# A change to a kernel

A Trainium2 kernel in raw Bass. Each change is traced through the code before it is run; then its result is given, and at the end why.

## The inputs

From the reference program:

~~~python
D_MODEL = 1024
BATCH = 1
SEQ = 256
DEPTH = 2
HEAD_DIM = 64
ROT_DIM = HEAD_DIM // 4
ROPE_THETA = 500000.0
EPS = 1e-6
NEG = -1e30
FORCE_SCORE = 1e9
Q_BLOCK = 128
DSA_HEADS = 8
DSA_WIDTH = DSA_HEADS * HEAD_DIM
DSA_KV_RANK = 128
IDX_HEADS = 4
IDX_DIM = 64
DSA_TOPK_MAX = 256
POOL_GROUPS = 4
POOL_WINDOWS = (2, 4, 8, 16)
POOL_WIDTH = 512
POOL_GDIM = POOL_WIDTH // POOL_GROUPS
NSA_HEADS = 8
NSA_KV_HEADS = 2
NSA_REP = NSA_HEADS // NSA_KV_HEADS
NSA_WIDTH = NSA_HEADS * HEAD_DIM
NSA_KV_COLS = 2 * NSA_KV_HEADS * HEAD_DIM
CMP_LEN = 32
CMP_STRIDE = 16
CMP_HIDDEN = 128
SEL_BLOCK = 64
SEL_N = 8
WINDOW = 256
D_FF = 2816
IN_SPLITS = (
    DSA_WIDTH,
    DSA_KV_RANK,
    IDX_HEADS * IDX_DIM,
    IDX_DIM,
    IDX_HEADS,
    POOL_WIDTH,
    NSA_WIDTH,
    NSA_KV_COLS,
    NSA_KV_COLS,
    NSA_KV_COLS,
    NSA_HEADS * 3,
    3 * D_MODEL,
)
N_IN = sum(IN_SPLITS)
kernel_name = "hybrid_dsa_pool_nsa_macaron"
_drawn_inputs = setup_inputs
def setup_inputs(seed: int = 0) -> dict:
    key = jax.random.key(seed)
    ks = jax.random.split(key, 32)
    def nrm(k, shape, scale):
        return jax.random.normal(k, shape, jnp.float32) * scale
    def gain(k, shape):
        return 1.0 + 0.05 * jax.random.normal(k, shape, jnp.float32)
    L, D, F = DEPTH, D_MODEL, D_FF
    start = jax.random.randint(ks[1], (BATCH, 1), 0, 1024)
    positions = (start + jnp.arange(SEQ, dtype=jnp.int32)[None, :]).astype(jnp.int32)
    return {
        "x": nrm(ks[0], (BATCH, SEQ, D), 1.0),
        "positions": positions,
        "ffn1_norm": gain(ks[2], (L, D)),
        "ffn1_gate": nrm(ks[3], (L, D, F), D ** -0.5),
        "ffn1_up": nrm(ks[4], (L, D, F), D ** -0.5),
        "ffn1_down": nrm(ks[5], (L, F, D), F ** -0.5),
        "mix_norm": gain(ks[6], (L, D)),
        "w_in": nrm(ks[7], (L, D, N_IN), D ** -0.5),
        "dsa_kv_norm": gain(ks[8], (L, DSA_KV_RANK)),
        "dsa_w_ukv": nrm(ks[9], (L, DSA_KV_RANK, 2 * HEAD_DIM), DSA_KV_RANK ** -0.5),
        "pool_w": nrm(ks[10], (L, POOL_GROUPS, POOL_GDIM, POOL_GDIM), POOL_GDIM ** -0.5),
        "pool_scale": gain(ks[11], (L, POOL_WIDTH)),
        "nsa_cmp_pos": nrm(ks[12], (L, 2, CMP_LEN, HEAD_DIM), 0.02),
        "nsa_cmp_w1": nrm(ks[13], (L, 2, CMP_LEN * HEAD_DIM, CMP_HIDDEN), (CMP_LEN * HEAD_DIM) ** -0.5),
        "nsa_cmp_w2": nrm(ks[14], (L, 2, CMP_HIDDEN, HEAD_DIM), CMP_HIDDEN ** -0.5),
        "proj_a": nrm(ks[15], (L, DSA_WIDTH, D), DSA_WIDTH ** -0.5),
        "proj_b": nrm(ks[16], (L, POOL_WIDTH, D), POOL_WIDTH ** -0.5),
        "proj_c": nrm(ks[17], (L, NSA_WIDTH, D), NSA_WIDTH ** -0.5),
        "w_out": nrm(ks[18], (L, D, D), D ** -0.5),
        "ffn2_norm": gain(ks[19], (L, D)),
        "ffn2_gate": nrm(ks[20], (L, D, F), D ** -0.5),
        "ffn2_up": nrm(ks[21], (L, D, F), D ** -0.5),
        "ffn2_down": nrm(ks[22], (L, F, D), F ** -0.5),
        "final_norm": gain(ks[23], (D,)),
    }
def setup_inputs(seed=0):
    import zlib
    import numpy as np
    out = dict(_drawn_inputs(seed))
    spreads = {}
    factors = {'dsa_kv_norm': 4.217, 'nsa_cmp_pos': 8.0}
    for name, (base, spread) in spreads.items():
        noise = np.random.default_rng([zlib.crc32(name.encode()), seed]).standard_normal(out[name].shape)
        drawn = base * np.exp(spread * noise) if base else spread * noise
        out[name] = __import__('jax').numpy.asarray(drawn.astype(out[name].dtype))
    for name, factor in factors.items():
        out[name] = (out[name] * factor).astype(out[name].dtype)
    return out
~~~

## The kernel

This version passes the check below. Parts that the changes do not touch are left out, as marked.

~~~python
import math
from contextlib import ExitStack
import numpy as np
import concourse.bass as bass
from concourse import mybir
F32 = mybir.dt.float32
F32R = mybir.dt.float32r
I32 = mybir.dt.int32
ALU = mybir.AluOpType
ACT = mybir.ActivationFunctionType
AX = mybir.AxisListType
P = 128
L, S, D, F = 2, 256, 1024, 2816
TOKS = S // P
KT = D // P
HD, HALF_ROT = 64, 8
EPS = 1e-6
NEG = -1e30
TAKEN = -3e38
THETA = 500000.0
TOPK = min(256, S // 4)
N_CMP = (S - 32) // 16 + 1
WINDOWS = (2, 4, 8, 16)
UNIT = 2048
RING = 3
CREDIT = RING
PARTS = 2
PART = UNIT // PARTS
FCH = 256
FI = F // FCH
FFN_UNITS = 3 * FI
MIX_UNITS = 33
LAYER_UNITS = 2 * FFN_UNITS + MIX_UNITS
assert FFN_UNITS % RING == 0 and MIX_UNITS % RING == 0
PAD_UNITS = RING
C_CKV, C_IK, C_IW, C_GATE = 0, 128, 192, 196
C_S = 220
C_IQ, C_KVC, C_KVS, C_KVW, C_QN, C_QD, C_U = 220, 476, 732, 988, 1244, 1756, 2268
ZC = 2780
Z_CHUNKS = 6
CHUNKS = 12
W_G1, W_GM, W_G2, W_KVG, W_PSC, W_POS = 0, 8, 16, 24, 25, 29
W_UKV, W_POOL, W_W2 = 61, 189, 701
W_SMALL = 829
W1C = 2 * 16 * P
K_ID, K_FREQ = 0, 128
KC_FIRST = K_FREQ + HALF_ROT
K_CB, K_CMPB, K_VALID, K_BAND = (KC_FIRST + o for o in (0, 256, 288, 290))
BAND0 = P + max(WINDOWS)
BANDC = BAND0 + P
KC = K_BAND + len(WINDOWS) * BANDC
BATCHES = (
    [("sel", qt, g) for qt in range(2) for g in range(2)]
    + [("win", qt, g) for qt in range(2) for g in range(2)]
    + [("cmp", qt, 0) for qt in range(2)]
    + [("dsa", qt, g) for qt in range(2) for g in range(2)]
)
NB = len(BATCHES)
LEAD = 2
WARM_UP = 16
def keys_of(b):
    kind, qt, _ = BATCHES[b]
    return N_CMP if kind == "cmp" else P * (qt + 1)
def heads_of(b):
    return 8 if BATCHES[b][0] == "cmp" else 4
def turns_of(b):
    kind, qt, _ = BATCHES[b]
    if kind == "cmp":
        return [[(h, 0) for h in range(4)], [(h, 0) for h in range(4, 8)]]
    blocks = [(h, kb) for h in range(4) for kb in range(qt + 1)]
    return [blocks[i : i + 4] for i in range(0, len(blocks), 4)]
def turn_names(b):
    return [f"p{b}_{j}" for j in range(len(turns_of(b)))]
def turn_order():
    names = ["ckv", "kv", "ik", "iq", "kd", "kvc", "ksw", "qn0", "qn1", "hid", "qd0", "qd1", "gelt", "cmpo"]
    names += turn_names(0)
    extra = {0: ["band0"], 1: ["band1"], 2: ["yb0"], 3: ["yb1"]}
    for k in range(12):
        names += turn_names(k + 1) + extra.get(k, [])
    names += ["yc0", "yc1"] + turn_names(13) + ["ya0", "ya1", "mg0", "mg1", "mg2", "mg3"]
    return names
TURNS = turn_order()
TURN_AT = {n: i for i, n in enumerate(TURNS)}
PER_BANK = [len(TURNS[0::2]), len(TURNS[1::2])]
def trunk(nc, x_in, pos_in, stream, small_in, w1_in, const_in, final_in, out):
    ctx = ExitStack()
    with ctx:
        def sb(name, shape, dt=F32):
            return ctx.enter_context(nc.sbuf_tensor(name, shape, dt))
        def sem(name):
            return ctx.enter_context(nc.semaphore(name))
        raw = [sb(f"raw{i}", [P, UNIT]) for i in range(RING)]
        whi = [sb(f"whi{i}", [P, UNIT], F32R) for i in range(RING)]
        wlo = [sb(f"wlo{i}", [P, UNIT], F32R) for i in range(RING)]
        x = sb("x", [P, TOKS, D])
        xhi = sb("xhi", [P, KT, S], F32R)
        xlo = sb("xlo", [P, KT, S], F32R)
        z = sb("z", [P, TOKS, ZC])
        gates = sb("gates", [P, TOKS, 3 * D])
        gain = z[:, 0, 0:D]
        w1 = gates[:, :, :].rearrange("p t c -> p (t c)")[:, 0:W1C].rearrange("p (y k h) -> p y k h", y=2, k=16)
        ybhi = sb("ybhi", [P, 4, S], F32R)
        yblo = sb("yblo", [P, 4, S], F32R)
        small = sb("small", [P, W_SMALL])
        const = sb("const", [P, KC])
        ident = const[:, K_ID : K_ID + P]
        shared_q = sb("shared_q", [P, 2048])
        qnT = shared_q[:, 0:1024].rearrange("p (a t) -> p a t", a=4)
        qdT = shared_q[:, 1024:2048].rearrange("p (a t) -> p a t", a=4)
        h = shared_q[:, 0:512].rearrange("p (t c) -> p t c", t=TOKS)
        tg = shared_q[:, 512:1024].rearrange("p (t c) -> p t c", t=TOKS)
        hThi = [ybhi[:, 0:2, :], ybhi[:, 2:4, :]]
        hTlo = [yblo[:, 0:2, :], yblo[:, 2:4, :]]
        ikd = sb("ikd", [P, TOKS, 2, HD])
        kd = sb("kd", [P, TOKS, 2, HD])
        iqT = sb("iqT", [P, 2, S])
        oacc = iqT[:, :, :].rearrange("p a t -> p (a t)")
        ikT = sb("ikT", [P, S])
        kdT = sb("kdT", [P, S])
        kswT = sb("kswT", [P, 2, S])
        zkv = sb("zkv", [P, TOKS, P])
        ckvT = sb("ckvT", [P, S])
        kvcT = sb("kvcT", [P, 4, S])
        pooledT = kvcT
        sm = sb("sm", [P, 1024])
        probs = sb("probs", [P, 1024])
        pT = sb("pT", [P, 8, P])
        y = sb("y", [P, TOKS, 2, 512])
        work = sb("work", [P, TOKS, S])
        top8 = sb("top8", [P, TOKS, 8])
        trig = sb("trig", [P, 2, TOKS, 16])
        cos16, sin16 = trig[:, 0], trig[:, 1]
        rot = sb("rot", [P, 2, TOKS, 8, 16])
        stat = sb("stat", [P, 64])
        ss, ms, msh, rs, t0, t1, rs_half, rs_sq = (stat[:, 2 * i : 2 * i + 2] for i in range(8))
        sskv, kms, kmsh, rkv, kt0, kt1 = (stat[:, 16 + 2 * i : 18 + 2 * i] for i in range(6))
        unread = stat[:, 28:29]
        posf = stat[:, 30:32]
        negmax = stat[:, 32:40]
        rowmax = stat[:, 40:48]
        sums = [stat[:, 48 + 8 * i : 56 + 8 * i] for i in range(2)]
        sig = sb("sig", [P, TOKS, 24])
        fac = sb("fac", [P, 8])
        windows = sm[:, 0 : 2 * 16 * 2 * N_CMP].rearrange("p (y k g n) -> p y k g n", y=2, k=16, g=2)
        ROWS = 2 * N_CMP
        hid_v, hid_t = oacc[0:ROWS, 0:256], oacc[0:ROWS, 256:512]
        gelT = oacc[:, 0 : 2 * ROWS].rearrange("p (y n) -> p y n", y=2)
        kcT = sb("kcT", [P, 16])
        vc = ikd[:, 0, :, :]
        posi = sb("posi", [P, TOKS], I32)
        ang = rot[:, 0, :, :, :].rearrange("p t h d -> p (t h d)")[:, 0 : 5 * 16].rearrange("p (s t f) -> p s t f", s=5, t=TOKS)
        def bank(name):
            return ctx.enter_context(nc.psum_tensor(name, [P, 512], F32))
        G = [bank("G0"), bank("G1")]
        T = [bank("T0"), bank("T1")]
        SC = [bank("SC0"), bank("SC1")]
        O = [bank("O0"), bank("O1")]
        ACC = [[SC[0], SC[1]], [O[0], O[1]]]
        raw_in = [sem(f"raw_in{i}") for i in range(RING)]
        hi_done = sem("hi_done")
        lo_done = sem("lo_done")
        unit_used = sem("unit_used")
        x_in_sem = [sem(f"x_in_sem{i}") for i in range(TOKS)]
        first_const_in_sem = sem("first_const_in_sem")
        const_in_sem = sem("const_in_sem")
        pos_in_sem = sem("pos_in_sem")
        small_in_sem = sem("small_in_sem")
        w1_in_sem = sem("w1_in_sem")
        final_in_sem = sem("final_in_sem")
        x_up = sem("x_up")
        xt_filled = sem("xt_filled")
        xhi_done = sem("xhi_done")
        xlo_done = sem("xlo_done")
        squares_done = sem("squares_done")
        rstd_done = sem("rstd_done")
        gu_filled = sem("gu_filled")
        tanh_done = sem("tanh_done")
        h_done = sem("h_done")
        ht_filled = sem("ht_filled")
        ht_hi_done = sem("ht_hi_done")
        ht_lo_done = sem("ht_lo_done")
        acc_done = sem("acc_done")
        g_filled = sem("g_filled")
        gz_drained = sem("gz_drained")
        gp_drained = sem("gp_drained")
        t_filled = sem("t_filled")
        t_drained = [sem("t_drained0"), sem("t_drained1")]
        t_hi_done = sem("t_hi_done")
        s_filled = sem("s_filled")
        s_drained = sem("s_drained")
        index_summed = sem("index_summed")
        o_filled = sem("o_filled")
        o_drained = sem("o_drained")
        negmax_done = sem("negmax_done")
        exp_done = sem("exp_done")
        roped = sem("roped")
        kv_squares = sem("kv_squares")
        gate_tanh = sem("gate_tanh")
        shifted = sem("shifted")
        windows_done = sem("windows_done")
        gelu_inner = sem("gelu_inner")
        gelu_tanh = sem("gelu_tanh")
        gelu_done = sem("gelu_done")
        y_done = sem("y_done")
        merged_done = sem("merged_done")
        out_ready = sem("out_ready")
        out_sent = sem("out_sent")
        dve_step = sem("dve_step")
        pool_step = sem("pool_step")
        block = ctx.enter_context(nc.Block())
        class Steps:
            def __init__(self, eng, s):
                self.eng, self.s, self.n = eng, s, 0
            def restart(self):
                self.eng.sem_clear(self.s)
                self.n = 0
            def then(self, ins, between=None):
                ins.then_inc(self.s, 1)
                self.n += 1
                if between:
                    between()
                self.eng.wait_ge(self.s, self.n)
# ... lines 223 to 234 left out
        def turn_bank(name):
            return T[TURN_AT[name] % 2]
        def mark_drained(ins, name):
            ins.then_inc(t_drained[TURN_AT[name] % 2], 1)
# ... lines 239 to 291 left out
        def _(pool):
# ... lines 293 to 299 left out
            def rope(cols, heads, last):
# ... lines 301 to 307 left out
                o = pool.tensor_tensor(v[:, :, :, 0:16], a, b, ALU.add)
# ... lines 309 to 321 left out
            then(pool.tensor_scalar(turns, a0, float(np.float32(1 / (2 * np.pi))), magic, ALU.mult, ALU.add))
            then(pool.tensor_scalar(turns, turns, -magic, None, ALU.add))
            then(pool.tensor_scalar(a2, turns, 1.0 / 4096, magic, ALU.mult, ALU.add))
            then(pool.tensor_scalar(a2, a2, -magic, 4096.0, ALU.add, ALU.mult))
            then(pool.tensor_tensor(a3, turns, a2, ALU.subtract))
            rest = 2 * np.pi
            for bits in (9, 21, 33, 45):
                part = np.floor(rest * 2.0**bits) / 2.0**bits
                rest -= part
                for src in (a2, a3):
                    then(pool.tensor_scalar(sq, src, -float(part), None, ALU.mult))
                    then(pool.tensor_tensor(a0, a0, sq, ALU.add))
            then(pool.tensor_scalar(a0, a0, 0.5, None, ALU.mult))
            then(pool.tensor_tensor(sq, a0, a0, ALU.mult))
            for series, start in ((a1, 1), (a2, 0)):
                n = start + 14
                then(pool.tensor_scalar(series, sq, series_term(n), series_term(n - 2), ALU.mult, ALU.add))
                for k in range(n - 4, start - 1, -2):
                    then(pool.tensor_tensor(series, series, sq, ALU.mult))
                    then(pool.tensor_scalar(series, series, series_term(k), None, ALU.add))
# ... lines 342 to 344 left out
            for i in range(2):
                pool.tensor_scalar(cos16[:, :, 8 * i : 8 * i + 8], a3, -2.0, 1.0, ALU.mult, ALU.add)
            pool.tensor_scalar(sin16[:, :, 0:8], a2, -2.0, None, ALU.mult)
            then(pool.tensor_scalar(sin16[:, :, 8:16], a2, 2.0, None, ALU.mult))
            with pool.Fori(0, L) as l:
# ... lines 350 to 372 left out
                for gg in range(4):
                    y_, g = gg // 2, gg % 2
                    for ko in range(2):
# ... lines 376 to 378 left out
                        posn = small[:, W_POS + 16 * y_ + 8 * ko : W_POS + 16 * y_ + 8 * ko + 8]
                        ins = pool.tensor_tensor(
                            windows[:, y_, k, g, :], tokens, posn.unsqueeze(2).to_broadcast([P, 8, N_CMP]), ALU.add)
# ... lines 382 to 387 left out
        def _(act):
# ... lines 389 to 481 left out
            def mixer(l):
# ... lines 483 to 497 left out
                def drain(name, dst, src, **kw):
                    act.wait_ge(t_filled, filled(l, name))
                    mark_drained(act.activation(dst, src, kw.pop("func", ACT.Copy), **kw), name)
# ... lines 501 to 524 left out
                def drain_probs(b):
# ... lines 526 to 528 left out
                    for j, name in enumerate(turn_names(b)):
                        n = len(turns_of(b)[j])
                        drain(
                            name, pT[0:rows, 4 * j : 4 * j + n, :].rearrange("p b q -> p (b q)"),
                            turn_bank(name)[0:rows, 0 : n * P],
                        )
                def split_y(name, dst, ks):
                    tok = int(name[-1]) if name[:2] in ("yc", "ya") else MERGED_ORDER[int(name[-1])][0]
                    act.wait_ge(t_filled, filled(l, name))
                    act.activation(
                        dst[:, ks : ks + 4, tok * P : (tok + 1) * P],
                        turn_bank(name)[:, :].rearrange("p (k t) -> p k t", k=4), ACT.Copy,
# ... lines 541 to 556 left out
                drain("ckv", ckvT[:, :], turn_bank("ckv")[:, 0:S], scale=small[:, W_KVG : W_KVG + 1])
                split(l, at, 5)
                drain_z(4)
                drain("ik", ikT[:, :], turn_bank("ik")[:, 0:S])
                split(l, at, 6)
                drain_z(5)
                drain("iq", iqT[:, :, :].rearrange("p a t -> p (a t)"), turn_bank("iq")[:, :])
                split(l, at, 7)
                drain_z(6)
                drain("kd", kdT[:, :], turn_bank("kd")[:, 0:S])
                kvc = turn_bank("kvc")[:, :].rearrange("p (y t) -> p y t", y=2)
# ... lines 568 to 571 left out
                act.dma_start(kvcT[HD:P, :, 0 : S - 1], kvcT[0:HD, :, 1:S]).then_inc(shifted, 16)
# ... lines 573 to 575 left out
                drain("ksw", kswT[:, :, :].rearrange("p a t -> p (a t)"), turn_bank("ksw")[:, :])
# ... lines 577 to 579 left out
                for j in range(2):
                    drain(
                        f"qn{j}", qnT[:, 2 * j : 2 * j + 2, :].rearrange("p a t -> p (a t)"),
                        turn_bank(f"qn{j}")[:, :],
# ... lines 584 to 587 left out
                act.activation(hid_t, hid_t, ACT.Tanh, scale=0.7978845608028654).then_inc(gelu_tanh, 1)
                split(l, at, 11)
                drain_z(10)
                for j in range(2):
                    drain(
                        f"qd{j}", qdT[:, 2 * j : 2 * j + 2, :].rearrange("p a t -> p (a t)"),
                        turn_bank(f"qd{j}")[:, :],
                    )
                drain("gelt", gelT.rearrange("p y n -> p (y n)"), turn_bank("gelt")[:, 0 : 2 * ROWS])
# ... lines 597 to 600 left out
                act.activation(kcT[:, 0:N_CMP], turn_bank("cmpo")[:, 0:N_CMP], ACT.Copy, scale=0.5)
                drain(
                    "cmpo", vc[0:N_CMP, :, :].rearrange("p g d -> p (g d)"), turn_bank("cmpo")[0:N_CMP, 64:192],
# ... lines 604 to 608 left out
                for k in range(12):
# ... lines 610 to 616 left out
                    if k < 2:
                        drain(
                            f"band{k}", pooledT[:, 2 * k : 2 * k + 2, :].rearrange("p g t -> p (g t)"),
                            turn_bank(f"band{k}")[:, :],
                        )
                    elif k < 4:
                        name = f"yb{k - 2}"
                        act.wait_ge(t_filled, filled(l, name))
                        for g in range(2):
                            gg = 2 * (k - 2) + g
                            ins = act.activation(
                                ybhi[:, gg, :], turn_bank(name)[:, g * S : (g + 1) * S], ACT.Copy,
# ... lines 629 to 669 left out
        def _(dve):
# ... lines 671 to 686 left out
            def rsqrt(sumsq, m, mh, r, a, b, n, between=None):
                def then(ins):
                    steps.then(ins, between)
                then(dve.tensor_scalar(m, sumsq, 1.0 / n, EPS, ALU.mult, ALU.add))
                dve.tensor_scalar(r.bitcast(I32), m.bitcast(I32), -0.5, float(0x5F3759DF), ALU.mult, ALU.add)
                then(dve.tensor_scalar(mh, m, -0.5, None, ALU.mult))
                for _ in range(3):
                    then(dve.tensor_tensor(a, r, r, ALU.mult))
                    then(dve.tensor_tensor(b, a, mh, ALU.mult))
                    then(dve.scalar_tensor_tensor(r, b, 1.5, r, ALU.add, ALU.mult))
# ... lines 697 to 724 left out
            def ffn(l, occ):
# ... lines 726 to 732 left out
                def swiglu(g, tok, chain):
                    dve.wait_ge(tanh_done, g * 2 + tok + 1)
                    chain(dve.scalar_tensor_tensor(h[:, tok, :], tg[:, tok, :], 1.0, G[tok][:, 0:FCH], ALU.add, ALU.mult))
# ... lines 736 to 744 left out
                def x_update(tok):
# ... lines 746 to 749 left out
                    for half in range(2):
                        sl = slice(half * 512, half * 512 + 512)
                        dve.scalar_tensor_tensor(
                            x[:, tok, sl], ACC[tok][half][:, :], 0.25, x[:, tok, sl], ALU.mult, ALU.add
# ... lines 754 to 789 left out
            def mixer(l):
                at = FFN_UNITS
                then = steps.then
                def index_scores(qt):
# ... lines 794 to 796 left out
                    for hh in range(4):
# ... lines 798 to 801 left out
                        else:
                            ins = dve.scalar_tensor_tensor(w, r, iw, w, ALU.mult, ALU.add)
# ... lines 804 to 808 left out
                    then(dve.tensor_tensor(w, w, const[:, K_CB + S - n : K_CB + S], ALU.add))
# ... lines 810 to 817 left out
                def selection_bias():
# ... lines 819 to 822 left out
                    for qt in range(2):
                        n = P * (qt + 1)
                        w = work[:, qt, 0:n]
                        ins = dve.tensor_tensor(w, w, const[:, K_CB + S - n : K_CB + S], ALU.min)
                    then(ins)
                def mask_and_max(b):
# ... lines 829 to 835 left out
                    else:
                        bias = const[:, K_CB + S - n : K_CB + S]
# ... lines 838 to 841 left out
                    for hh in range(nh):
                        ins = dve.tensor_tensor_reduce(
                            sm[:, hh * w : hh * w + n], SC[hh % 2][:, (hh // 2) * n : (hh // 2 + 1) * n], bias,
                            1.0, -3.4e38, ALU.add, ALU.max, rowmax[:, hh : hh + 1],
# ... lines 846 to 849 left out
                def drain_o(b):
                    kind, qt, g = BATCHES[b]
                    nh = heads_of(b)
                    f = fac[:, 0:nh]
                    dve.wait_ge(exp_done, l * NB + b + 1)
                    then(dve.reciprocal(f, sums[b % 2][:, 0:nh]))
                    if kind != "dsa":
                        j = ("cmp", "sel", "win").index(kind)
                        gate = sig[:, qt, 8 * j + 4 * g : 8 * j + 4 * g + nh]
                        if kind == "cmp":
                            then(dve.scalar_tensor_tensor(
                                f, f, const[:, K_VALID + qt : K_VALID + qt + 1], gate, ALU.mult, ALU.mult))
                        else:
                            then(dve.tensor_tensor(f, f, gate, ALU.mult))
                    dve.wait_ge(o_filled, l * NB + b + 1)
                    src = O[b % 2][:, 0 : nh * HD].rearrange("p (h d) -> p h d", d=HD)
                    fb = f.unsqueeze(2).to_broadcast([P, nh, HD])
                    branch = 0 if kind == "dsa" else 1
                    dst = y[:, qt, branch, 256 * g : 256 * g + nh * HD].rearrange("p (h d) -> p h d", d=HD)
                    if kind in ("dsa", "sel"):
                        dve.tensor_tensor(dst, src, fb, ALU.mult).then_inc(o_drained, 1)
                    else:
                        tmp = oacc[:, 0 : nh * HD].rearrange("p (h d) -> p h d", d=HD)
                        dve.tensor_tensor(tmp, src, fb, ALU.mult).then_inc(o_drained, 1)
                        dve.wait_ge(o_drained, l * NB + b + 1)
                        ins = dve.tensor_tensor(dst, dst, tmp, ALU.add)
                        if kind == "cmp":
                            ins.then_inc(y_done, 1)
                        else:
                            then(ins)
                def split_y(name, n_hi, dst_hi, dst_lo, ks):
                    tok = int(name[-1]) if name[:2] in ("yc", "ya") else MERGED_ORDER[int(name[-1])][0]
                    dve.wait_ge(t_hi_done, l * 10 + n_hi)
                    sl = slice(tok * P, (tok + 1) * P)
                    mark_drained(dve.tensor_tensor(
                        dst_lo[:, ks : ks + 4, sl], turn_bank(name)[:, :].rearrange("p (k t) -> p k t", k=4),
                        dst_hi[:, ks : ks + 4, sl].bitcast(F32), ALU.subtract), name)
                def gated(b_, branch, half, tok):
                    f = 24 + 4 * b_ + 2 * half + tok
                    wait_g(dve, l, f)
                    if b_ == 0 and half == 0:
                        dve.wait_ge(gz_drained, l * 24 + 24)
                    own = gates[:, tok, branch * D + half * 512 : branch * D + half * 512 + 512]
                    total = gates[:, tok, D + half * 512 : D + half * 512 + 512]
                    dve.scalar_tensor_tensor(own, own, 1.0, G[tok][:, :], ALU.add, ALU.mult).then_inc(gp_drained, 1)
                    dve.wait_ge(gp_drained, l * 12 + f - 24 + 1)
                    if b_:
                        ins = dve.tensor_tensor(total, total, own, ALU.add)
                        if b_ == 2:
                            ins.then_inc(merged_done, 1)
                        else:
                            then(ins)
                dve.wait_ge(gate_tanh, l + 1)
                then(dve.tensor_scalar(sig[:, :, :], sig[:, :, :], 0.5, 0.5, ALU.mult, ALU.add))
                dve.wait_ge(kv_squares, l * 2 + 2)
                rsqrt(sskv, kms, kmsh, rkv, kt0, kt1, P)
                split(l, at, 3)
                split(l, at, 4)
                split(l, at, 5)
                dve.wait_ge(t_filled, filled(l, "kv"))
                for tok in range(TOKS):
                    ins = dve.tensor_scalar(
                        zkv[:, tok, :], turn_bank("kv")[:, tok * P : (tok + 1) * P], rkv[:, tok : tok + 1], None, ALU.mult
                    )
                mark_drained(ins, "kv")
                split(l, at, 6)
                split(l, at, 7)
                dve.wait_ge(const_in_sem, 16)
                index_scores(0)
                split(l, at, 8)
                index_scores(1)
                split(l, at, 9)
                split(l, at, 10)
                dve.wait_ge(t_filled, filled(l, "hid"))
                mark_drained(dve.tensor_copy(hid_v, turn_bank("hid")[0:ROWS, 0:256]), "hid")
                wait_drained(dve, l, "hid")
                then(dve.tensor_tensor(hid_t, hid_v, hid_v, ALU.mult))
                then(dve.tensor_scalar(hid_t, hid_t, 0.044715, 1.0, ALU.mult, ALU.add))
                dve.tensor_tensor(hid_t, hid_t, hid_v, ALU.mult).then_inc(gelu_inner, 1)
                split(l, at, 11)
                dve.wait_ge(gelu_tanh, l + 1)
                dve.scalar_tensor_tensor(hid_t, hid_t, 1.0, hid_v, ALU.add, ALU.mult).then_inc(gelu_done, 1)
                mask_and_max(0)
                split(l, at, 12)
                mask_and_max(1)
                split(l, at, 13)
                for k in range(12):
                    c, tok = Z_CHUNKS + k // 2, k % 2
                    if tok:
                        split(l, at, 2 * c + 2)
                    drain_o(k)
                    if k == 8:
                        selection_bias()
                    if k + LEAD < NB:
                        mask_and_max(k + LEAD)
                    if k < 8:
                        topk_round()
                    if 2 <= k < 4:
                        name = f"yb{k - 2}"
                        dve.wait_ge(t_hi_done, l * 10 + k - 1)
                        for g in range(2):
                            gg = 2 * (k - 2) + g
                            ins = dve.scalar_tensor_tensor(
                                yblo[:, gg, :], turn_bank(name)[:, g * S : (g + 1) * S],
                                small[:, W_PSC + gg : W_PSC + gg + 1], ybhi[:, gg, :].bitcast(F32),
                                ALU.mult, ALU.subtract)
                        mark_drained(ins, name)
                    if tok:
                        split(l, at, 2 * c + 3)
                for j in range(2):
                    split_y(f"yc{j}", 3 + j, xhi, xlo, 0)
                gated(0, 1, 0, 0)
                gated(0, 1, 0, 1)
                split(l, at, 26)
                drain_o(12)
                gated(0, 1, 1, 0)
                gated(0, 1, 1, 1)
                split(l, at, 27)
                drain_o(13)
                gated(1, 2, 0, 0)
                gated(1, 2, 0, 1)
                split(l, at, 28)
                for j in range(2):
                    split_y(f"ya{j}", 5 + j, xhi, xlo, 4)
                gated(1, 2, 1, 0)
                gated(1, 2, 1, 1)
                split(l, at, 29)
                def split_mg(j):
                    split_y(f"mg{j}", 7 + j, xhi, xlo, 4 * MERGED_ORDER[j][1])
                gated(2, 0, 0, 0)
                gated(2, 0, 0, 1)
                split(l, at, 30)
                gated(2, 0, 1, 0)
                split_mg(0)
                split_mg(1)
                gated(2, 0, 1, 1)
                split_mg(2)
                split(l, at, 31)
                split_mg(3)
                def x_update(half, tok):
                    sl = slice(half * 512, half * 512 + 512)
                    wait_g(dve, l, 36 + 2 * half + tok)
                    dve.scalar_tensor_tensor(
                        x[:, tok, sl], G[tok][:, :], 0.5, x[:, tok, sl], ALU.mult, ALU.add
                    ).then_inc(x_up, 1)
# ... lines 995 to 1024 left out
        def _(pe):
# ... lines 1026 to 1031 left out
            def lift(l, which, tok, half):
# ... lines 1033 to 1036 left out
                for k in range(4):
                    c = half * 512 + k * P
                    ins = pe.transpose(T[half][:, k * P : (k + 1) * P], x[:, tok, c : c + P], ident)
# ... lines 1040 to 1054 left out
            def ffn(l, occ):
# ... lines 1056 to 1080 left out
                def turn_h(n):
                    pe.wait_ge(h_done, n * 2)
                    for k in range(2):
                        for tok in range(TOKS):
                            ins = pe.transpose(
                                T[0][:, k * S + tok * P : k * S + (tok + 1) * P], h[:, tok, k * P : (k + 1) * P], ident)
# ... lines 1087 to 1130 left out
            def mixer(l):
# ... lines 1132 to 1159 left out
                def open_turn(name, *needs):
                    wait_drained(pe, l, *needs, opening=name)
                    return turn_bank(name)
                def turn(name, tiles, rows=P):
                    t = open_turn(name)
                    for n, src in enumerate(tiles):
                        ins = pe.transpose(t[0:rows, n * P : (n + 1) * P], src, ident)
# ... lines 1167 to 1188 left out
                    scores(b + 2, qT, keys, pairs, qt, keys_of(b))
                def batch_turn(b):
                    n = keys_of(b)
                    w = 16 if n == N_CMP else n
                    bw = min(n, P)
                    pe.wait_ge(exp_done, l * NB + b + 1)
                    for j, name in enumerate(turn_names(b)):
                        turn(
                            name, [probs[:, hh * w + kb * P : hh * w + kb * P + bw] for hh, kb in turns_of(b)[j]],
                            rows=bw)
                def batch_values(b):
                    kind, qt, g = BATCHES[b]
                    if b >= 2:
                        pe.wait_ge(o_drained, l * NB + b - 1)
                    wait_drained(pe, l, *turn_names(b))
                    for j, name in enumerate(turn_names(b)):
                        for n, (hh, kb) in enumerate(turns_of(b)[j]):
                            grp = hh % 2
                            if kind == "cmp":
                                lhs, rhs, last = pT[0:N_CMP, 4 * j + n, :], vc[0:N_CMP, grp, :], True
                            else:
                                v = {
                                    "sel": z[:, kb, C_KVS + 128 + HD * grp : C_KVS + 128 + HD * (grp + 1)],
                                    "win": z[:, kb, C_KVW + 128 + HD * grp : C_KVW + 128 + HD * (grp + 1)],
                                    "dsa": zkv[:, kb, HD:P],
                                }[kind]
                                lhs, rhs, last = pT[:, 4 * j + n, :], v, kb == qt
                            ins = pe.matmul(O[b % 2][:, hh * HD : (hh + 1) * HD], lhs, rhs, start=kb == 0, stop=last)
                    ins.then_inc(o_filled, 1)
                def wait_roped(n):
                    pe.wait_ge(roped, l * 8 + n)
                def pairs_of(col, n):
                    return [z[:, tok, col + P * pr : col + P * (pr + 1)] for pr in n for tok in range(TOKS)]
                chunk(0, 0)
                lift(l, 1, 1, 0)
                lift(l, 1, 1, 1)
                chunk(1, 0)
                chunk(0, 1)
                chunk(1, 1)
                pe.wait_ge(gz_drained, l * 24 + 3)
                turn("ckv", [z[:, tok, C_CKV : C_CKV + P] for tok in range(TOKS)])
                chunk(2, 0)
                t = open_turn("kv", "ckv")
                for tok in range(TOKS):
                    ins = pe.matmul(
                        t[:, tok * P : (tok + 1) * P], ckvT[:, tok * P : (tok + 1) * P], small[:, W_UKV : W_UKV + P],
                        start=True, stop=True)
                ins.then_inc(t_filled, 1)
                wait_roped(2)
                turn("ik", [ikd[:, tok, :, :].rearrange("p a d -> p (a d)") for tok in range(TOKS)])
                chunk(2, 1)
                turn("iq", pairs_of(C_IQ, range(2)))
                chunk(3, 0)
                wait_roped(4)
                turn("kd", [kd[:, tok, :, :].rearrange("p a d -> p (a d)") for tok in range(TOKS)])
                turn("kvc", pairs_of(C_KVC, range(2)))
                wait_drained(pe, l, "ik", "iq")
                scores(0, iqT, ikT, range(2), 0, P)
                chunk(3, 1)
                wait_roped(6)
                turn("ksw", pairs_of(C_KVS, [0]) + pairs_of(C_KVW, [0]))
                scores(1, iqT, ikT, range(2), 1, S)
                chunk(4, 0)
                wait_roped(7)
                turn("qn0", pairs_of(C_QN, [0, 1]))
                turn("qn1", pairs_of(C_QN, [2, 3]))
                chunk(4, 1)
                t = open_turn("hid")
                pe.wait_ge(windows_done, l + 1)
                pe.wait_ge(w1_in_sem, l * 16 + 16)
                for y_ in range(2):
                    for k in range(16):
                        ins = pe.matmul(
                            t[0:ROWS, P * y_ : P * (y_ + 1)], windows[:, y_, k, :, :].rearrange("p g n -> p (g n)"),
                            w1[:, y_, k, :], start=k == 0, stop=k == 15)
                ins.then_inc(t_filled, 1)
                chunk(5, 0)
                wait_roped(8)
                turn("qd0", pairs_of(C_QD, [0, 1]))
                turn("qd1", pairs_of(C_QD, [2, 3]))
                batch_scores(0)
                t = open_turn("gelt")
                pe.wait_ge(gelu_done, l + 1)
                for y_ in range(2):
                    ins = pe.matmul(
                        t[:, ROWS * y_ : ROWS * (y_ + 1)], hid_t[:, P * y_ : P * (y_ + 1)], ident[0:ROWS, 0:ROWS],
                        start=True, stop=True)
                ins.then_inc(t_filled, 1)
                chunk(5, 1)
                t = open_turn("cmpo", "gelt")
                for g in range(2):
                    pe.matmul(
                        t[g * HD : (g + 1) * HD, 0:N_CMP], small[:, W_W2 : W_W2 + HD],
                        gelT[:, 0, g * N_CMP : (g + 1) * N_CMP], start=True, stop=True)
                for g in range(2):
                    ins = pe.matmul(
                        t[0:N_CMP, 64 + g * HD : 64 + (g + 1) * HD], gelT[:, 1, g * N_CMP : (g + 1) * N_CMP],
                        small[:, W_W2 + HD : W_W2 + 2 * HD], start=True, stop=True)
                ins.then_inc(t_filled, 1)
                batch_turn(0)
                batch_scores(1)
                for k in range(12):
                    c, tok = Z_CHUNKS + k // 2, k % 2
                    chunk(c, tok)
                    batch_values(k)
                    batch_turn(k + 1)
                    if k + LEAD < NB:
                        batch_scores(k + LEAD)
                    if k < 2:
                        pe.wait_ge(const_in_sem, 16)
                        pe.wait_ge(gz_drained, l * 24 + 12)
                        t = open_turn(f"band{k}")
                        for g in range(2):
                            gg = 2 * k + g
                            u = [z[:, tk, C_U + gg * P : C_U + (gg + 1) * P] for tk in range(TOKS)]
                            band = const[:, K_BAND + gg * BANDC : K_BAND + (gg + 1) * BANDC]
                            pe.matmul(t[:, g * S : g * S + BAND0], u[0], band[:, 0:BAND0], start=g == 0, stop=False,
                                      skip_group_check=True)
                            ins = pe.matmul(t[:, g * S + P : (g + 1) * S], u[1], band[:, BAND0:BANDC], start=False,
                                            stop=True, skip_group_check=True)
                        ins.then_inc(t_filled, 1)
                    elif k < 4:
                        t = open_turn(f"yb{k - 2}", f"band{k - 2}")
                        for g in range(2):
                            gg = 2 * (k - 2) + g
                            ins = pe.matmul(
                                t[:, g * S : (g + 1) * S], small[:, W_POOL + gg * P : W_POOL + (gg + 1) * P],
                                pooledT[:, gg, :], start=True, stop=True)
                        ins.then_inc(t_filled, 1)
                def y_tiles(branch, tok):
                    return [y[:, tok, branch, k * P : (k + 1) * P] for k in range(4)]
                def project(b_, half, hi, lo, k0, toks=range(TOKS)):
                    for tok in toks:
                        f = 24 + 4 * b_ + 2 * half + tok
                        if f < 26:
                            pe.wait_ge(gz_drained, l * 24 + f - 1)
                        else:
                            pe.wait_ge(gp_drained, l * 12 + f - 25)
                        ins = unit_gemm(tok, 23 + 2 * b_ + half, hi, lo, k0, tok, True, True)
                        ins.then_inc(unit_used if tok else g_filled, 1)
                pe.wait_ge(y_done, l * 2 + 2)
                turn("yc0", y_tiles(1, 0))
                turn("yc1", y_tiles(1, 1))
                wait_drained(pe, l, "yb0", "yb1")
                project(0, 0, ybhi, yblo, 0)
                batch_values(12)
                batch_turn(13)
                project(0, 1, ybhi, yblo, 0)
                batch_values(13)
                wait_drained(pe, l, "yc0", "yc1")
                project(1, 0, xhi, xlo, 0)
                pe.wait_ge(o_drained, l * NB + NB)
                turn("ya0", y_tiles(0, 0))
                turn("ya1", y_tiles(0, 1))
                project(1, 1, xhi, xlo, 0)
                wait_drained(pe, l, "ya0", "ya1")
# ... lines 1345 to 1374 left out
            for _ in range(WARM_UP):
                pe.transpose(SC[0][:, 0:P], ident, ident)
# ... lines 1377 to 1404 left out
    gate = gate.reshape(D, 8, 3)[:, PAIRED].transpose(0, 2, 1).reshape(D, 24)
    pc = pc.reshape(8, HD, D)[PAIRED].reshape(512, D)
    cols = np.concatenate([ckv, ik, iw, gate, iq, kvc, kvs, kvw, cq, q, u, merge], axis=1)
    first = np.zeros((P, UNIT), np.float32)
    first[:, : KT * C_S] = _tiles(cols[:, :C_S])
    units = [first]
    for c in range(CHUNKS - 1):
        w = cols[:, C_S + c * 512 : C_S + (c + 1) * 512]
        units += [_tiles(w[:512]), _tiles(w[512:])]
    for w in (pb, pc, pa):
        units += [_tiles(w[:, :512]), _tiles(w[:, 512:])]
    for n in range(2):
        w = w_out[:, n * 512 : (n + 1) * 512]
        units += [_tiles(w[:512]), _tiles(w[512:])]
    return units
def _constants():
    c = np.zeros((P, KC), np.float32)
    r = np.arange(P)
    c[:, K_ID : K_ID + P] = np.eye(P)
    c[:, K_CB + P : K_CB + 2 * P] = np.where(r[None, :] <= r[:, None], 0.0, NEG)
    ends = np.arange(N_CMP) * 16 + 31
    for qt in range(2):
        t = qt * P + r
        ok = ends[None, :] <= t[:, None]
        c[:, K_CMPB + 16 * qt : K_CMPB + 16 * qt + N_CMP] = np.where(ok, 0.0, NEG)
        c[:, K_VALID + qt] = ok.any(axis=1)
    for g, w in enumerate(WINDOWS):
        s, t = np.arange(S)[:, None], np.arange(S)[None, :]
        band = ((s <= t) & (s > t - w)) / np.minimum(t + 1, w) - (s == t)
        o = K_BAND + g * BANDC
        c[:, o : o + BAND0] = band[:P, :BAND0]
        c[:, o + BAND0 : o + BANDC] = band[P:, P:]
    exps = -np.arange(0, 2 * HALF_ROT, 2, dtype=np.float32) / np.float32(2 * HALF_ROT)
    c[:, K_FREQ : K_FREQ + HALF_ROT] = np.float64(THETA) ** exps.astype(np.float64)
    return c
def kernel(x, positions, ffn1_norm, ffn1_gate, ffn1_up, ffn1_down, mix_norm, w_in,
           dsa_kv_norm, dsa_w_ukv, pool_w, pool_scale, nsa_cmp_pos, nsa_cmp_w1, nsa_cmp_w2,
           proj_a, proj_b, proj_c, w_out, ffn2_norm, ffn2_gate, ffn2_up, ffn2_down, final_norm):
    import concourse.bacc as _bacc
    from concourse.bass_utils import run_bass_kernel_spmd as _run
    a = [np.asarray(v) for v in (
        x, positions, ffn1_norm, ffn1_gate, ffn1_up, ffn1_down, mix_norm, w_in, dsa_kv_norm, dsa_w_ukv, pool_w,
        pool_scale, nsa_cmp_pos, nsa_cmp_w1, nsa_cmp_w2, proj_a, proj_b, proj_c, w_out, ffn2_norm, ffn2_gate,
        ffn2_up, ffn2_down, final_norm)]
    (x, positions, ffn1_norm, ffn1_gate, ffn1_up, ffn1_down, mix_norm, w_in, dsa_kv_norm, dsa_w_ukv, pool_w,
     pool_scale, nsa_cmp_pos, nsa_cmp_w1, nsa_cmp_w2, proj_a, proj_b, proj_c, w_out, ffn2_norm, ffn2_gate,
     ffn2_up, ffn2_down, final_norm) = a
    units = []
    small = np.zeros((L + 1, P, W_SMALL), np.float32)
    w1 = np.zeros((L, P, W1C), np.float32)
    for l in range(L):
        units += _ffn_units(ffn1_gate[l], ffn1_up[l], ffn1_down[l])
        units += _mix_units(w_in[l], proj_a[l], proj_b[l], proj_c[l], w_out[l])
        units += _ffn_units(ffn2_gate[l], ffn2_up[l], ffn2_down[l])
        s = small[l]
        s[:, W_G1 : W_G1 + 8] = ffn1_norm[l].reshape(8, P).T
        s[:, W_GM : W_GM + 8] = mix_norm[l].reshape(8, P).T
        s[:, W_G2 : W_G2 + 8] = ffn2_norm[l].reshape(8, P).T
        s[:, W_KVG] = dsa_kv_norm[l]
        s[:, W_PSC : W_PSC + 4] = pool_scale[l].reshape(4, P).T
        s[:, W_POS : W_POS + 32] = nsa_cmp_pos[l].reshape(2, 16, P).transpose(2, 0, 1).reshape(P, 32)
        s[:, W_UKV : W_UKV + P] = dsa_w_ukv[l]
        s[:, W_POOL : W_POOL + 512] = pool_w[l].transpose(1, 0, 2).reshape(P, 512)
        s[:, W_W2 : W_W2 + P] = nsa_cmp_w2[l].transpose(1, 0, 2).reshape(P, P)
        w1[l] = nsa_cmp_w1[l].reshape(2, 16, P, P).transpose(2, 0, 1, 3).reshape(P, W1C)
    units += [np.zeros((P, UNIT), np.float32)] * PAD_UNITS
    arrays = {
        "x_in": x.reshape(S, D), "pos_in": positions.reshape(TOKS, P).T, "stream": np.stack(units), "small_in": small,
        "w1_in": w1, "const_in": _constants(), "final_in": final_norm,
    }
    nc = _bacc.Bacc("TRN2", target_bir_lowering=False, num_devices=1)
    args = []
    for name, v in arrays.items():
        arrays[name] = v = np.ascontiguousarray(v)
        args.append(nc.dram_tensor(name, v.shape, mybir.dt.from_np(v.dtype), kind="ExternalInput").ap())
    args.append(nc.dram_tensor("out", (S, D), F32, kind="ExternalOutput").ap())
    trunk(nc, *args)
    r = _run(nc, [arrays], core_ids=[0])
    return r.results[0]["out"].reshape(1, S, D)
~~~

## The check

Each version is built for the chip and then run in the instruction-level simulator with its race detector on. The run must end, and the outputs must be finite and agree with the reference within bounds. A version can fail by a data race, a semaphore race, a deadlock, NaN or inf, wrong values, a read of memory that it has not written, or a refusal by the build. The simulator fills memory that was never written with NaN and refuses most reads of bytes that still belong to an earlier tile.

## Change 1, to the kernel above

~~~diff
--- before.py
+++ after.py
@@ -143,7 +143,8 @@
         fac = sb("fac", [P, 8])
         windows = sm[:, 0 : 2 * 16 * 2 * N_CMP].rearrange("p (y k g n) -> p y k g n", y=2, k=16, g=2)
         ROWS = 2 * N_CMP
-        hid_v, hid_t = oacc[0:ROWS, 0:256], oacc[0:ROWS, 256:512]
+        HID = 32 + ROWS
+        hid_v, hid_t, hid_odd = (oacc[0:HID, P * i : P * (i + 1)] for i in range(3))
         gelT = oacc[:, 0 : 2 * ROWS].rearrange("p (y n) -> p y n", y=2)
         kcT = sb("kcT", [P, 16])
         vc = ikd[:, 0, :, :]
@@ -921,7 +922,8 @@
                 split(l, at, 9)
                 split(l, at, 10)
                 dve.wait_ge(t_filled, filled(l, "hid"))
-                mark_drained(dve.tensor_copy(hid_v, turn_bank("hid")[0:ROWS, 0:256]), "hid")
+                then(dve.tensor_copy(hid_odd, turn_bank("hid")[64 : 64 + HID, 0:P]))
+                mark_drained(dve.tensor_tensor(hid_v, turn_bank("hid")[0:HID, 0:P], hid_odd, ALU.add), "hid")
                 wait_drained(dve, l, "hid")
                 then(dve.tensor_tensor(hid_t, hid_v, hid_v, ALU.mult))
                 then(dve.tensor_scalar(hid_t, hid_t, 0.044715, 1.0, ALU.mult, ALU.add))
@@ -1256,11 +1258,12 @@
                 t = open_turn("hid")
                 pe.wait_ge(windows_done, l + 1)
                 pe.wait_ge(w1_in_sem, l * 16 + 16)
-                for y_ in range(2):
-                    for k in range(16):
+                for k in range(16):
+                    for y_ in range(2):
+                        row = 64 * (k % 2) + 32 * y_
                         ins = pe.matmul(
-                            t[0:ROWS, P * y_ : P * (y_ + 1)], windows[:, y_, k, :, :].rearrange("p g n -> p (g n)"),
-                            w1[:, y_, k, :], start=k == 0, stop=k == 15)
+                            t[row : row + ROWS, 0:P], windows[:, y_, k, :, :].rearrange("p g n -> p (g n)"),
+                            w1[:, y_, k, :], start=k < 2, stop=k >= 14)
                 ins.then_inc(t_filled, 1)
                 chunk(5, 0)
                 wait_roped(8)
@@ -1271,7 +1274,8 @@
                 pe.wait_ge(gelu_done, l + 1)
                 for y_ in range(2):
                     ins = pe.matmul(
-                        t[:, ROWS * y_ : ROWS * (y_ + 1)], hid_t[:, P * y_ : P * (y_ + 1)], ident[0:ROWS, 0:ROWS],
+                        t[:, ROWS * y_ : ROWS * (y_ + 1)], hid_t[32 * y_ : 32 * y_ + ROWS, :],
+                        ident[32 * y_ : 32 * y_ + ROWS, 32 * y_ : 32 * y_ + ROWS],
                         start=True, stop=True)
                 ins.then_inc(t_filled, 1)
                 chunk(5, 1)
~~~

### Trace

**1. Hunks in order.**
- Views: `HID = 32 + ROWS`. `hid_v, hid_t, hid_odd` become three [HID, 128] slices of `oacc`, which is the storage of `iqT`.
- DVE: a copy of turn bank partitions 64 up into `hid_odd`, then an add of PSUM and `hid_odd` into `hid_v`, which marks "hid" drained.
- PE, hid: the loops are swapped, and the output row is `64*(k%2) + 32*y_`, columns 0:128, with `start=k < 2, stop=k >= 14`.
- PE, gelt: the stationary operand is `hid_t[32*y_ : 32*y_+ROWS, :]` and the moving operand is a diagonal block of `ident`. The output columns are unchanged.

**2. Sizes.** N_CMP = (256-32)//16+1 = 15, ROWS = 30, HID = 62. `oacc` is [128, 512]. `hid_v` is columns 0:128, `hid_t` 128:256, `hid_odd` 256:384, all on partitions 0:62. They are disjoint and in bounds. No allocation grows.

**3. hid matmuls, by hand.**
- k=0: y_=0 writes rows 0:30 and y_=1 writes rows 32:62, both with start.
- k=1: rows 64:94 and 96:126, both with start.
- k=8: rows 0:30 and 32:62, start False, stop False.
- k=14 closes the first two groups and k=15 closes the others.

Each group gets 8 of the 16 k values. Four groups are open in one bank at once. Can one group's start clear another's bits? The Trainium skill's PSUM page gives the cleared region as the bank times the quadrants written, and here each group owns one quadrant (0, 1, 2, 3). The start at k=1 therefore leaves quadrants 0 and 1 alone, and the sums are right.

**4. Legality of these outputs.** The stationary operand is [128, 30], the moving one [128, 128], and the output starts at 0, 32, 64 or 96. Those are column tile positions, and all operands contract over 128 rows from row 0. Different column tiles may share a bank. Start partition 96 is among the positions given for the column tile. Whether a group check dislikes interleaved groups is not visible. The hardware rule is met.

**5. Partitions never written by this turn.** The DVE reads rows 64:126 and 0:62, so rows 94, 95, 30 and 31 are read but not written by "hid". Are they NaN? TURNS gives ckv 0, kv 1, ik 2, iq 3, kd 4, kvc 5, ksw 6, qn0 7, qn1 8, hid 9, so hid uses T[1]. The preceding user of T[1] is qn0: `pairs_of(C_QN, [0, 1])` makes four tiles, written to all 128 rows and 512 columns. Clearing bits does not clear data. The four rows hold finite query values, written before `t_filled` reached hid's count.

**6. DVE operands.** The copy takes 62 partitions from 64 to an output on partition 0. The add has one PSUM input and one SBUF input, both starting at partition 0. No instruction has two PSUM inputs. `then` waits on the copy before the add reads `hid_odd`. The add increments the drained count of T[1], once as before. `wait_drained(dve, l, "hid")` covers the read of `hid_v`. The released bank has had both of its reads, since the copy finished before the add.

**7. Overwriting iqT.** `hid_odd` lies on columns that `scores` reads from `iqT`. `scores(0, ...)` and `scores(1, ...)` are issued before the hid matmuls. The Trainium skill's TensorE page says matmuls start and complete in program order, so `t_filled` for hid implies that both have ended. The DVE waits on it. Closed.

**8. GELU.** Square, scale, multiply, Tanh and the final multiply run over 62 partitions of `hid_t` and `hid_v`. Every row was written by the add. Rows 30:32 carry unused finite values. `hid_t` is now 128 columns and both y_ halves sit on partitions, so the ACT line needs no change. `gelu_done` is raised at the last write.

**9. gelt operands.** y_=0 takes `hid_t[0:30, :]` with `ident[0:30, 0:30]`. y_=1 takes `hid_t[32:62, :]` with `ident[32:62, 32:62]`. The second block is on the diagonal of `np.eye(P)`, so it is an identity. Both operands start at partition 32 and match. The outputs are `t[:, 0:30]` and `t[:, 30:60]`, as gelT expects. Values are right if the writes land.

**10. gelt row tiles.** Which rows of the array do the two matmuls use? Before, both contracted over partitions 0:30, one row tile. Now y_=0 contracts over row group 0 and y_=1 over row group 1, since the row position comes from the SBUF start partition. Both write all 128 partitions of the same bank: gelt is turn 12 (qd0 10, qd1 11), so T[0], every quadrant, 30 fp32 columns each.

The Trainium skill's PSUM page states that different row tiles cannot access one PSUM bank at the same time and that software must keep them apart. Two such writes into one bank × quadrant raise the collision error from 4 columns up. Here there are 30.

**11. Does a line order them?** The loop body issues `pe.matmul(...)` for y_=0 and then y_=1 with nothing between. The only increment is `ins.then_inc(t_filled, 1)` after the loop, and `pe.wait_ge(gelu_done, l + 1)` stands before it. In-order start and completion does not help: tiles with different row groups start about 4 ns apart and run concurrently. Disjoint columns do not help either, since the bank is the unit.

**12. Comparison inside the kernel.** `mask_and_max` reads `SC[hh % 2]`, so heads of different parity go to different banks. The new gelt pair is not split that way. The hid matmuls escape, since all contract over 128 rows.

**13. Remaining places.** The gelt drain writes gelT on `oacc` columns 0:60. `hid_v` is there, and its last reader precedes `gelu_done`, which the PE waited on. `hid_t` at 128:256 is not overlapped. `cmpo` reads gelT after `wait_drained` on "gelt". Only `dve_step` gains a count, with its own wait in `then`, so no deadlock appears.

**14. Weighing.** Arithmetic, initialisation, counts and space hold. The fault is the gelt pair: two row tiles writing T[0] with no wait between. It is present in each layer on every schedule. The residual doubt is whether the checker models row-tile conflicts, and a lesser one is the builder's view of output partition 96. The forecast is a PSUM bank conflict reported as a data race.

Verdict before the run: it fails with a data race (chance of passing: 33 in 100).

### Result

The version failed with a data race.

~~~text
PsumBankConflict: PSUM bank conflict (core 0): PE WRITE(T0) and the earlier PE WRITE(T0) both use PSUM bank 2, partitions 0-31, and nothing orders them: the earlier instruction is PE instruction #1229 and engine PE is only synchronized with PE instructions through #1220. PSUM collision: two Tensor Engine matmuls from different row tiles (stationary operands at SBUF partitions 0 and 32, tiling mode 32x128) write the same PSUM bank quadrant (partitions 0-127 and 0-127) without ordering. The PE array runs different row tiles of one tiling mode concurrently; on trn2 this is NRT error 1004 (PSUM_COLLISION) at 4 or more fp32 columns per matmul and silently wrong sums at 1-2 columns.
Prior Instruction I-3972 :  PE Matmult wait:S[gelu_done]>=R[PE_tmp_3871] out=[dt.float32@T0_set:[[512, 128], [1, 30]]] in=[dt.float32@const_set:[[1514, 30], [1, 30]], dt.float32@iqT_set+128:[[512, 30], [1, 128]]] start_tensor_calc=True stop_tensor_calc=True tile_size=(32, 128) tile_position=(0, 0) 
Current Instruction I-3973 :  PE Matmult out=[dt.float32@T0_set+30:[[512, 128], [1, 30]]] in=[dt.float32@const_set+48480:[[1514, 30], [1, 30]], dt.float32@iqT_set+16512:[[512, 30], [1, 128]]] start_tensor_calc=True stop_tensor_calc=True tile_size=(32, 128) tile_position=(32, 0)  update:S[t_filled]++1
~~~

## Trying a fix

Step 10 found this fault. I-3972 and I-3973 are the `gelt` pair for y_=0 and y_=1: stationary `hid_t` at SBUF partitions 0 and 32, 30 columns each, both writing T0 over partitions 0-127. Contracting both from partition 0 over HID rows gives them one row tile.

~~~diff
--- before.py
+++ after.py
@@ -1275,6 +1275,6 @@
                 for y_ in range(2):
                     ins = pe.matmul(
-                        t[:, ROWS * y_ : ROWS * (y_ + 1)], hid_t[32 * y_ : 32 * y_ + ROWS, :],
-                        ident[32 * y_ : 32 * y_ + ROWS, 32 * y_ : 32 * y_ + ROWS],
+                        t[:, ROWS * y_ : ROWS * (y_ + 1)], hid_t[0:HID, :],
+                        ident[0:HID, 32 * y_ : 32 * y_ + ROWS],
                         start=True, stop=True)
                 ins.then_inc(t_filled, 1)
~~~

Both matmuls contract over partitions 0:62 from start 0, so no second row tile touches T0. The columns of `ident` select rows 0:30 and 32:62; every other row meets a zero. Rows 30 and 31 of `hid_t` must be finite, and they come from old query values. No count or allocation changes. The remaining risk is a later fault that the collision hid, which seems small because the hid turn already ran. Chance of passing: 90 in 100.

The patched version passed the check.

The pass bears out that the pair was the fault; it was not run on a chip. The patch cures it: both matmuls share one row tile, with no wait added, and the split hid sums, the DVE add and the 62-row GELU all stay. It gives up the 30-row contraction: rows 30 and 31 must stay finite, since they now meet zeros. An increment on the first matmul and a wait before the second would also do.

## Why change 1 failed

The rule comes from the PSUM page of the Trainium skill: two TensorE writes from different row tiles must not be in one bank × quadrant at the same time, and software must keep them apart. Before the change both stationary operands covered partitions 0:30, so one row tile served the pair and queue order was enough.

A chip would be harmed: the page measured error 1004 at 4 or more fp32 columns per matmul. This kernel on a chip: not run.

The trace in hindsight. Steps 10 and 11 decided it, and both hold. The result settles the doubt of step 14 whether the checker models row tiles. It also shows that the run got past the interleaved groups, the doubt of step 4, and that the build accepted the hid outputs at partition 96, the lesser doubt of step 14, and the patched version passed with both in place.

Step 5 came to matter twice: the patched version also contracts over rows 30 and 31, so the finite leftovers of qn0 now enter a product with zero. Step 7 leaned on the `scores` body, which is left out.

To carry over. When a change moves the operands of a matmul that contracts over few rows to another SBUF start partition, list the row tile of each neighbouring matmul and the bank it writes; two different row tiles of one tiling mode need separate banks or quadrants, or a wait or an explicit drain between them. Zeros in the other operand can select rows from one common start, if every row they mask is finite.
